# A change to a kernel

A Trainium2 kernel in Tile. Each change is traced through the code before it is run; then its result is given, and at the end why.

## The inputs

From the reference program:

~~~python
D_MODEL = 1024
BATCH = 1
SEQ = 1024
DEPTH = 1
GRID_W = 64
CTX_LEN = 256
N_HEADS = 8
QK_NOPE_DIM = 64
QK_ROPE_DIM = 32
V_HEAD_DIM = 64
QK_DIM = QK_NOPE_DIM + QK_ROPE_DIM
Q_LORA_RANK = 384
KV_LORA_RANK = 256
ROPE_BASE = 10000.0
Q_BLOCK = 128
LRU_WIDTH = 1280
LRU_BLOCKS = 10
LRU_BLOCK_W = LRU_WIDTH // LRU_BLOCKS
LRU_CONV_W = 4
LRU_C = 8.0
FFN_DIM = 2816
FFN_CONV_W = 3
EPS = 1e-6
OFF_KV = Q_LORA_RANK
OFF_KR = OFF_KV + KV_LORA_RANK
OFF_XB = OFF_KR + QK_ROPE_DIM
OFF_YB = OFF_XB + LRU_WIDTH
OFF_G = OFF_YB + LRU_WIDTH
IN_DIM = OFF_G + 2 * D_MODEL
kernel_name = "hybrid_mla_rglru_convffn_dit_block"
~~~

The reference program's inputs, by name, type and shape:

~~~text
x: float32 [1, 1024, 1024]
c: float32 [1, 1024]
ctx: float32 [1, 256, 1024]
c_ctx: float32 [1024]
w_mod: float32 [1, 1024, 6144]
b_mod: float32 [1, 6144]
norm1_g: float32 [1, 1024]
w_in: float32 [1, 1024, 5280]
b_gate: float32 [1, 2048]
q_norm_g: float32 [1, 384]
kv_norm_g: float32 [1, 256]
w_uq: float32 [1, 384, 768]
w_ukv: float32 [1, 256, 1024]
w_o_attn: float32 [1, 512, 1024]
lru_conv_w: float32 [1, 4, 1280]
lru_conv_b: float32 [1, 1280]
lru_w_a: float32 [1, 2, 10, 128, 128]
lru_b_a: float32 [1, 2, 1280]
lru_w_x: float32 [1, 2, 10, 128, 128]
lru_b_x: float32 [1, 2, 1280]
lru_lambda: float32 [1, 2, 1280]
w_o_lru: float32 [1, 1280, 1024]
w_out: float32 [1, 1024, 1024]
norm2_g: float32 [1, 1024]
w_up: float32 [1, 1024, 5632]
ffn_conv_w: float32 [1, 3, 2816]
ffn_conv_b: float32 [1, 2816]
w_down: float32 [1, 2816, 1024]
final_g: float32 [1024]
~~~

## The kernel

This version passes the check below. Parts that the changes do not touch are left out, as marked.

~~~python
from contextlib import ExitStack
from functools import partial
from itertools import islice
import numpy as np
import concourse.bass as bass
import concourse.tile as tile
from concourse import bass_isa, mybir
from concourse.masks import make_identity
F32 = mybir.dt.float32
F32R = mybir.dt.float32r
AF = mybir.ActivationFunctionType
OP = mybir.AluOpType
PSUM = bass.MemoryType.PSUM
RED = bass_isa.ReduceOp
P = 128
D = 1024
T = 1024
# ... lines 18 to 27 left out
NB = W // P
F = 2816
NF = F // P
# ... lines 31 to 34 left out
class Plan:
    def __init__(self):
        self.steps = {}
    def add(self, name, engine, cost, after, step=None):
        self.steps[name] = engine, cost, after, step
    def run(self):
        steps = self.steps
        users = {n: [] for n in steps}
        for n, (_, _, after, _) in steps.items():
            for m in after:
                users[m].append(n)
        left = {}
# ... lines 47 to 67 left out
        for step in order:
# ... lines 69 to 77 left out
_VOFF = {}
# ... lines 79 to 83 left out
class Block:
# ... lines 85 to 95 left out
    def fetch(self, src, n=D, pin=False):
        raw = self.wp.tile([P, D], F32, tag="wraw", bufs=3, name=self.name("wraw"))
        i = self.nc.sync.dma_start(raw[:, :n], src)
        if pin:
            self.tc.keep_in_program_order(i)
        return raw
# ... lines 102 to 117 left out
    def product(self, outs, wts, nk, before=lambda k: None):
# ... lines 119 to 125 left out
    def vec(self, key, j=0):
        o, _ = _VOFF[key]
        return self.vecs[:, o + j:o + j + 1]
    def run(self):
# ... lines 130 to 139 left out
        self.x2_d = [dt([P, D], f"x2d{n}") for n in range(T // P)]
# ... lines 141 to 144 left out
        with ExitStack() as ctx:
# ... lines 146 to 159 left out
            with pool("h", side="right") as hp:
                self.big = lambda n, dt=F32R: hp.tile([P, T], dt, tag="big", bufs=2 * NB, name=n)
# ... lines 162 to 190 left out
    def start(self):
# ... lines 192 to 200 left out
        with self.pool("st", side="right") as sp:
# ... lines 202 to 232 left out
            last = []
            counts = dict(w=0, k=0, x=0)
            for step in ORDER:
                what = step if step in "wk" else "x"
# ... lines 237 to 241 left out
                last = [name]
# ... lines 243 to 256 left out
            def square(g, h):
                pin(nc.scalar.activation(sq[g][h], x[g][:, 4 * h:4 * h + 4, :], AF.Square))
# ... lines 259 to 339 left out
    def rowscale(self, pool, xt, junk):
        nc = self.nc
        ss = pool.tile([P, 1], F32, tag="ss", bufs=4, name=self.name("ss"))
        nc.scalar.activation(junk, xt, AF.Square, accum_out=ss)
        sd = pool.tile([P, 1], F32, tag="sd", bufs=4, name=self.name("sd"))
        nc.scalar.activation(sd, ss, AF.Sqrt, bias=self.eps, scale=1.0 / D)
        r = pool.tile([P, 1], F32, tag="rs", bufs=4, name=self.name("rs"))
        nc.vector.reciprocal(r, sd)
        return r
# ... lines 349 to 367 left out
        nc.scalar.activation(hi, ps, AF.Copy, scale=g)
# ... lines 369 to 513 left out
    def lru(self):
# ... lines 515 to 540 left out
        with self.pool("lru") as sp, tc.manual_schedule(engines={mybir.EngineType.PE, mybir.EngineType.Activation,
# ... lines 542 to 555 left out
            def fetch():
                if todo:
                    m = todo.pop(0)
                    raws.append(self.fetch(a["wz"][m]) if m >= 0 else
                                self.fetch(a["wg"][-1 - m].rearrange("p a b -> p (a b)"), 4 * P))
# ... lines 561 to 571 left out
            def merge_gate(m):
                st = self.merge_gate(m, *ready.pop(0))
                prepare()
                nc.gpsimd.dma_start(self.gl_d[m], st)
            def conv(b, ps):
# ... lines 577 to 585 left out
                nc.scalar.activation(xh, xc, AF.Copy)
                return xc, xh, xl
            def gate(b, d, x, w, xh, xl):
                pg = pp.tile([P, 3 * 512], F32, tag="z", bufs=2, name=self.name("g"))
                outs = [(pg[:, c0:c0 + n], lambda k, p, c0=c0, n=n: (xh if p == 0 else xl)[:, c0:c0 + n]) for c0, n in SEGS]
                self.product(outs, lambda k, p: w[p][:, 2 * d + x, :], 1)
                t = T5(("ta", "tb")[x], "gate", bufs=2)
                nc.scalar.activation(t, pg[:, :A], AF.Sigmoid, bias=self.vec(("ba", "bx")[x], 2 * b + d))
                return t
            class Chain:
# ... lines 596 to 602 left out
                def less(c):
# ... lines 604 to 606 left out
                    nc.vector.scalar_tensor_tensor(s, s, 2.0, s, op0=OP.subtract, op1=OP.mult)
                def root(c):
                    nc.scalar.activation(c.s, c.s, AF.Sqrt, scale=-1.0)
                def scan(c):
                    av, u, s = c.r, c.u, c.s
                    nc.vector.tensor_tensor(u, u, s, op=OP.mult)
                    cs, ls = slice(T, A), slice(0, T)
# ... lines 614 to 621 left out
            def out(b, gy):
                so = sp.tile([P, 2, T], F32R, tag="lo", bufs=1, name=self.name("lruo"))
                self.split(gy, so[:, 0, :], so[:, 1, :])
                nc.gpsimd.dma_start(self.lru_d[b], so.bitcast(F32))
            def gate_weights(b):
                w = [sp.tile([P, 4, P], F32R, tag=t, bufs=1, name=self.name(t)) for t in ("ghi", "glo")]
                self.split(raws.pop(0)[:, :4 * P], *[t.rearrange("p a b -> p (a b)") for t in w])
                fetch()
                return w
            for _ in range(3):
                fetch()
            prepare()
            prepare()
            gy, chains = None, []
            for b in range(NB + 1):
# ... lines 637 to 641 left out
                for c in chains:
                    c.exp()
                for c in chains:
# ... lines 645 to 647 left out
                if not new:
                    merge_gate(next(rest))
                    for c in chains:
                        c.root()
                for c in chains[:1]:
                    c.scan()
                if new:
                    xc, xh, xl = conv(b, ps)
                    nc.vector.tensor_tensor(xl, xc, xh.bitcast(F32), op=OP.subtract)
                for c in chains[1:]:
# ... lines 658 to 665 left out
                for m in islice(rest, 1):
                    merge_gate(m)
                if chains:
                    gated(old, chains[0].s, chains[1].s)
                if not new:
                    out(b - 1, old)
                for _ in range(3):
# ... lines 673 to 678 left out
                if chains:
                    out(b - 1, old)
                chains = [Chain(b, d, t[2 * d], t[2 * d + 1]) for d in range(2)]
                for c in chains:
# ... lines 683 to 685 left out
            for _ in late:
                pass
    def attention(self):
# ... lines 689 to 695 left out
        halves = (slice(0, 512), slice(512, T))
# ... lines 697 to 699 left out
        class Unit:
            pass
        def keys(h):
            kt = sp.tile([QK + 1, 2, A], F32R, tag="k", bufs=2, name=f"k{h}")
            for c0, n in SEGS:
                cols = slice(c0, c0 + n)
# ... lines 706 to 708 left out
        def values(h):
            for b in range(NT // 2):
                vt = sp.tile([P, 2, P], F32R, tag="v", bufs=8, name=f"v{h}_{b}")
# ... lines 712 to 719 left out
        def unit(i):
# ... lines 721 to 723 left out
            r.own, r.oth = slice(64 * r.e, 64 * r.e + 64), slice(64 - 64 * r.e, 128 - 64 * r.e)
            r.cols = halves[r.c]
            r.k, r.v = kv[r.h]
            r.q = qs.pop(i)
# ... lines 728 to 731 left out
        def peak(r, x):
            ps = bank(f"x{r.i}_{x}")
# ... lines 734 to 748 left out
        def peak_row(r):
# ... lines 750 to 753 left out
            nc.scalar.activation(r.q[QK:, 0, :], ps[QK:QK + 1, :], AF.Copy)
        def score(r, b):
            s = r.s[b] = bank(f"s{r.i}_{b}")
# ... lines 757 to 760 left out
        def weight(r, b):
            r.p[b] = sp.tile([P, QC], F32, tag="p", bufs=4, name=f"p{r.i}_{b}")
            nc.scalar.activation(r.p[b], r.s.pop(b), AF.Exp, scale=SCALE)
            r.ph[b] = sp.tile([P, QC], F32R, tag="ph", bufs=4, name=f"ph{r.i}_{b}")
            nc.scalar.activation(r.ph[b], r.p[b], AF.Copy)
        def lower(r, b):
            r.pl[b] = sp.tile([P, QC], F32R, tag="pl", bufs=4, name=f"pl{r.i}_{b}")
            nc.vector.tensor_tensor(r.pl[b], r.p[b], r.ph[b].bitcast(F32), op=OP.subtract)
        def add(r, b):
            if b == 0:
                return
            if b == 1:
                r.acc = sp.tile([P, QC], F32, tag="acc", bufs=2, name=f"acc{r.i}")
            nc.gpsimd.tensor_tensor(r.acc, r.p[0] if b == 1 else r.acc, r.p[b], op=OP.add)
        def value(r, b):
            if b == 0:
                r.o = pp.tile([P, QC], F32, tag="o", bufs=1, name=f"o{r.i}")
            for n, pt in enumerate((r.ph, r.pl)):
                nc.tensor.matmul(r.o, r.v[b // 2][:, b % 2, :], pt.pop(b), start=(b == 0 and n == 0), stop=(b == NT - 1 and n == 1))
# ... lines 780 to 782 left out
        def total_row(r):
            nc.scalar.activation(r.acc[0:1], total(r, bank(f"sum{r.i}"))[0:1], AF.Copy)
# ... lines 785 to 787 left out
        def out_a(r):
# ... lines 789 to 791 left out
            nc.scalar.activation(r.ao, r.o[r.oth], AF.Copy)
        def out_b(r):
            nc.vector.tensor_tensor(r.ao, r.o[r.own], r.ao, op=OP.add)
        def invert(h, c0, c1):
            spread = lambda d: d[:, c0:c1].rearrange("o (p q) -> (o p) q", p=P)
            rs = sp.tile([P, T // P], F32, tag="rs", bufs=2, name=f"rs{h}_{c0}")[:, :(c1 - c0) // P]
            nc.sync.dma_start(rs, spread(self.sum_d[h]))
            late.append(lambda: nc.vector.reciprocal(rs, rs))
            def back():
# ... lines 801 to 803 left out
                rows = slice(VD * (h % 2), VD * (h % 2 + 1))
# ... lines 805 to 809 left out
        def between(j):
            x, n = ao[j], inv[j]
            for cols in halves:
                normal(j, slice(0, P), cols, nc.gpsimd)
                yield
            for cols in halves:
                nc.scalar.activation(n[:, cols].bitcast(F32R), x[:, cols], AF.Copy)
                yield
                nc.vector.tensor_tensor(x[:, cols].bitcast(F32R), x[:, cols], n[:, cols], op=OP.subtract)
                yield
            for p, t in enumerate((n, x)):
                nc.sync.dma_start(self.at_d[j][:, p, :], t)
            yield
        self.at = [None] * 4
        def outputs_load():
            for j in range(3):
                self.at[j] = [self.big(f"at{j}_{p}") for p in range(2)]
                for p in range(2):
                    nc.sync.dma_start(self.at[j][p].bitcast(F32), self.at_d[j][:, p])
            self.at[3] = [self.big(f"at3_{p}") for p in range(2)]
        def parts_of(rows, cols):
            x, (hi, lo) = ao[3][rows, cols], [t[rows, cols] for t in self.at[3]]
            nc.scalar.activation(hi, x, AF.Copy)
            nc.vector.tensor_tensor(lo, x, hi.bitcast(F32), op=OP.subtract)
# ... lines 834 to 853 left out
        def project_f(m, j):
            if m < KT:
                raws[m, j] = self.fetch(a["wol"][m][:, 5 * P * j:5 * P * (j + 1)], 5 * P)
        def project_w(m, j):
            parts[m, j] = self._load_w(None, 5 * P, raws.pop((m, j)))
            project_f(m + 1, j)
        def project(u):
# ... lines 861 to 866 left out
            k, (wp, rp) = q // 3, ((0, 0), (0, 1), (1, 0))[q % 3]
            nc.tensor.matmul(f, (hi, lo)[wp][:, k * P:(k + 1) * P], lt[5 * j + k][rp][:, g * 512:(g + 1) * 512],
# ... lines 869 to 871 left out
            if j == 1:
                cut = slice(g * 512, (g + 1) * 512)
                def evacuate():
                    if v == 2:
                        hold["gb"], hold["st"] = self.stage("gb"), self.stage("yb")
                        nc.sync.dma_start(hold["gb"], self.gl_d[KT + m])
                    gb, st = hold["gb"], hold["st"]
                    nc.scalar.activation(st[:, cut], f, AF.Copy)
# ... lines 880 to 885 left out
        clear, after = [], []
        def settle(l):
            while l:
                l.pop(0)()
        def recurrence(lo, hi):
            for n in range(lo, hi):
                for p in range(2):
                    t = self.lt[n][p] = self.big(f"l{n}_{p}")
                    tc.keep_in_program_order(nc.sync.dma_start(t.bitcast(F32), self.lru_d[n][:, p, :]))
        with tc.manual_schedule(engines={mybir.EngineType.PE, mybir.EngineType.Activation, mybir.EngineType.DVE,
                                         mybir.EngineType.Pool}):
            gate = *self.load_w(a["wz"][M_GL + 15]), self.stage("gst")
# ... lines 898 to 904 left out
            def gate_part(k):
                for j, (wp, rp) in enumerate(((0, 0), (0, 1), (1, 0))):
                    for g in range(2):
                        nc.tensor.matmul(gps[g], gate[wp][:, k * P:(k + 1) * P], self.hrhs(g)(k, rp),
# ... lines 909 to 926 left out
            for i in range(N):
# ... lines 928 to 940 left out
                for b in B5:
# ... lines 942 to 944 left out
                    if b == 0 and old is not None:
                        lower(old, NT - 1)
                    if b == 2 and old is not None:
# ... lines 948 to 950 left out
                    if b < 2 and old is not None:
# ... lines 952 to 954 left out
                    if b == 1 and old is not None:
                        out_a(old)
                    if new is not None:
                        for y in islice(pieces, PIECES[b] if b < len(PIECES) else 0):
# ... lines 959 to 966 left out
                    if b == 0 and old is not None:
                        add(old, NT - 1)
                    elif b > 0:
                        add(r, b - 1)
                    if b == 2 and old is not None:
                        total_row(old)
                    settle(after)
                    if b in (5, 8) and late:
                        late.pop(0)()
# ... lines 976 to 980 left out
                    if i == N - 1:
                        if b == 1:
                            for cols in halves:
                                normal(3, slice(0, VD), cols, nc.gpsimd)
                        if b == 2:
                            for m in range(EARLY):
                                woa[m] = self.fetch(a["woa"][m], 4 * P)
                        if b in (3, 4):
                            parts_of(slice(0, VD), halves[b - 3])
                        if b in (5, 6):
                            woa[b - 5] = self.both_parts(woa[b - 5], "wlo")
                        if b == 9:
                            normal(3, slice(VD, P), halves[0], nc.vector)
                            parts_of(slice(VD, P), halves[0])
# ... lines 995 to 1003 left out
            for k in range(3):
                raw = self.big(f"wo{k}", F32)
                nc.scalar.dma_start(raw, a["wout"][k])
                self.wo.append((raw, self.big(f"woh{k}"), self.big(f"wol{k}")))
            sums = self.fp.tile([P, 512], F32, tag="f", bufs=2, name="sums")
            early_psum()
            early(0, (0, 1))
            total(r, sums)
# ... lines 1012 to 1017 left out
            nc.vector.reciprocal(rec[r.own], sums[r.own])
# ... lines 1019 to 1024 left out
    def stage(self, n):
        return self.wp.tile([P, T], F32, tag="st", bufs=2, name=self.name(n))
    def merge_gate(self, m, hi, lo):
        st = self.stage("gst")
# ... lines 1029 to 1039 left out
    def late_mod(self, sp):
        nc, a, tc = self.nc, self.a, self.tc
        for v in range(4):
            acc = sp.tile([P, D], F32, tag="macc", bufs=2, name=f"macc{v}")
            for k in range(KT):
                w = sp.tile([P, D], F32, tag="mw", bufs=2, name=f"mw{v}_{k}")
# ... lines 1046 to 1051 left out
                yield
# ... lines 1053 to 1057 left out
    def merge(self, ctx):
        tc, nc, a = self.tc, self.nc, self.a
        self.g1r, self.g2r = (self.mp.tile([P, D], F32, name=f"g{v}r") for v in range(2))
# ... lines 1061 to 1066 left out
        with self.pool("mrg", side="right") as sp:
            ld = lambda n: sp.tile([P, D], F32, tag="ld", bufs=4, name=n)
            with tc.manual_schedule(engines=self.engines | {mybir.EngineType.SP}):
                raws = [self.fetch(a["woa"][m], 4 * P) for m in range(3, 6)]
                self.stage("place")
# ... lines 1072 to 1074 left out
                nc.gpsimd.dma_start(self.g1r, self.mod_d[0].to_broadcast([P, D]))
# ... lines 1076 to 1078 left out
    def merged(self, ctx, ld, raws):
# ... lines 1080 to 1082 left out
        def fetch():
            if todo:
                raws.append(self.fetch(*todo.pop(0)))
        def prepare(m):
            parts[m] = self.both_parts(raws.pop(0), "whi" if m in (3, 4, 7) else "wlo")
            fetch()
# ... lines 1089 to 1093 left out
        def gated(m, ps, meanwhile=lambda: None):
            ga, yb = loads[m]
            cuts = [slice(g * 512, (g + 1) * 512) for g in range(2)]
            for g, c in enumerate(cuts):
                nc.vector.tensor_tensor(ga[:, c], ga[:, c], ps[g], op=OP.mult)
            meanwhile()
            for g, c in enumerate(cuts):
# ... lines 1101 to 1108 left out
        def out_weights(k):
            if k < len(self.wo):
                raw, *w = self.wo[k]
            else:
                raw, w = raws.pop(0), (self.big(f"woh{k}"), self.big(f"wol{k}"))
            self.split(raw, *w)
            if k >= len(self.wo):
                fetch()
# ... lines 1117 to 1120 left out
        for m in range(KT):
            if m in self.ya:
                ps = self.ya[m]
            else:
                ps = [self.fp.tile([P, 512], F32, tag="f", bufs=2, name=f"ya{m}_{g}") if g and m % 2 == 1 else
                      self.app.tile([P, 512], F32, tag="s", bufs=5, name=f"ya{m}_{g}")
# ... lines 1127 to 1140 left out
    def mix(self, t, *cuts):
        if cuts[0][0] == 0:
            self.ms = [self.wp.tile([P, KT, P], F32R, tag=("whi", "wlo")[p], bufs=self.spare, name=f"ms{p}_{t}") for p in range(2)]
        g, t4 = t // 4, t % 4
        for k0, k1 in cuts:
            self.split(self.mg[g][:, k0:k1, t4 * P:(t4 + 1) * P], *[m[:, k0:k1, :] for m in self.ms])
        return self.ms
    def projected(self, ld):
# ... lines 1149 to 1155 left out
        def turned(g, xs):
            hf = self.hf[g] = self.half(f"hf{g}")
            for k in range(KT):
                ps = self.fp.tile([P, 512], F32, tag="f", bufs=2, name=f"tq{g}_{k}")
# ... lines 1160 to 1162 left out
                if g == 0:
                    hi, lo = (b[:, k, :] for b in self.b0)
                    nc.vector.tensor_copy(hi, hf[:, k, :])
                    nc.vector.tensor_tensor(lo, hf[:, k, :], hi.bitcast(F32), op=OP.subtract)
                yield
        xs, scaled, due, last = [[], []], [lambda: None], [], T // P - 1
        xt = {}
        self.setup_up()
        def load(t):
            if t <= last:
                xt[t] = ld(f"xt{t}") if t > 3 else self.big(f"xt{t}", F32)
                nc.sync.dma_start(xt[t], a["x"][t * P:(t + 1) * P, :])
        def projected(t, ps):
            scaled.pop(0)()
            tmp = self.stage("gy")
            nc.vector.tensor_tensor(tmp, ps, self.g1r, op=OP.mult)
            nc.vector.tensor_tensor(xt[t], xt[t], tmp, op=OP.add)
            nc.gpsimd.dma_start(self.x2_d[t], xt[t])
            if t == 0:
                tc.keep_in_program_order(nc.gpsimd.dma_start(self.g2r, self.mod_d[3].to_broadcast([P, D])))
            if t == last:
                for f in (0, 1):
                    self.operand(f, 2)
            r = self.rowscale(self.wp, xt[t], self.stage("junk"))
            soon = t % 4 == 3
            if soon:
                xn = self.wp.tile([P, D], F32, tag="wraw", bufs=3, name=f"xn{t}") if t < last else self.big(f"xn{t}", F32)
            xs[t // 4].append(xn if soon else xt[t])
            scaled.append(partial(nc.vector.tensor_scalar, xs[t // 4][-1], xt[t], r, None, op0=OP.mult))
            if soon:
                scaled.pop()()
                scaled.append(lambda: None)
        load(0)
        load(1)
        for t in range(T // P):
            ms = self.ms
            load(t + 2)
            if t == last - 2:
# ... lines 1201 to 1206 stand in the diff
                turns = turned(0, xs[0])
            def before(k):
                if k >= (5 if t == 4 else 0):
                    next(turns, None)
                if k == 5 and due:
                    due.pop()()
# ... lines 1213 to 1220 stand in the diff
                due.pop()()
        self.ps_ctx.close()
        self.upp = self.ps_ctx.enter_context(self.pool("up_ps", space=PSUM))
        for f in (0, 1):
            self.times(f, 1)
        p1 = self.stage("p1")
# ... lines 1227 to 1238 stand in the diff
            next(turns)
            h0, h1 = self.hf
            if k < 4:
                nc.vector.tensor_tensor(h0[:, k, :], h1[:, k, :], h0[:, k, :], op=OP.subtract)
            else:
                nc.vector.tensor_tensor(h1[:, k - 4, :], h1[:, k, :], h1[:, k - 4, :], op=OP.subtract)
            if 0 < k < 5:
                self.right_parts(5, k - 1)
            self.times(k // 4, 2, (k % 4,))
            if k > 5:
                self.operand(k - 6, 5)
# ... lines 1250 to 1263 stand in the diff
        raw = (self.rg if i in (5, 4) else self.ra)[f]
        return raw[:, 512:] if i in (2, 3, 4) else raw[:, :512]
    def wsum(self, f, i, by=None):
        by = self.nc.vector if by is None else by
        a, g, s3 = self.ra[f], self.rg[f], self.s3[f]
        a11, a12, a21, a22 = a[:, :512], a[:, 512:], g[:, :512], g[:, 512:]
        out, x, y, op = {7: (s3, a11, a21, OP.subtract), 5: (a21, a21, a22, OP.add),
                         6: (a11, a21, a11, OP.subtract), 3: (a12, a12, a11, OP.subtract)}[i]
        by.tensor_tensor(out, x, y, op=op)
    def high(self, f, i):
        tag = ("whi", "wlo")[f] if f < 2 else {1: "whi", 4: "whi", 6: "wlo", 3: "wlo"}.get(i, "op")
        if tag == "op":
            t = self.ups.tile([P, D], F32R, tag="op", bufs=3, name=f"op{f}_{i}")
        else:
            t = self.wp.tile([P, D], F32R, tag=tag, bufs=self.spare, name=f"op{f}_{i}")
        self.op[f, i] = t[:, :512], t[:, 512:]
        self.nc.scalar.activation(t[:, :512], self.left(f, i), AF.Copy)
    def low(self, f, i):
        hi, lo = self.op[f, i]
        self.nc.vector.tensor_tensor(lo, self.left(f, i), hi.bitcast(F32), op=OP.subtract)
# ... lines 1284 to 1286 left out
    def right(self, i, k, p):
# ... lines 1288 to 1290 left out
    def right_parts(self, i, k):
        h0, h1 = self.hf
        if k % 2 == 0:
            self.bt[i, k // 2] = [self.big(f"b{i}_{k}_{p}") for p in range(2)]
        src = {5: h0, 6: h0, 7: h1}[i][:, k, :] if i > 4 else {4: h0, 3: h1}[i][:, 4 + k, :]
        self.split(src, *[self.right(i, k, p) for p in range(2)])
    def bank(self, f, i):
        n = f, {1: 0, 2: 0, 4: 0, 6: 1, 7: 1, 5: 2, 3: 2}[i]
        if n not in self.banks:
            self.banks[n] = self.upp.tile([P, 512], F32, tag="u", bufs=6, name=f"u{n[0]}_{n[1]}")
        return self.banks[n]
    def times(self, f, i, ks=range(4)):
        ps, w = self.bank(f, i), self.op[f, i]
        first, final = i in (1, 6, 5, 4), i in (2, 7, 3, 4)
        for k in ks:
            for j, (wp, rp) in enumerate(((0, 0), (0, 1), (1, 0))):
                self.nc.tensor.matmul(ps, w[wp][:, k * P:(k + 1) * P], self.right(i, k, rp), start=(first and k == 0 and j == 0),
                                      stop=(final and k == 3 and j == 2), skip_group_check=True)
    def c_first(self, f):
        self.nc.scalar.activation(self.p1[f], self.bank(f, 1), AF.Copy)
    def c_11(self, f):
        self.nc.scalar.activation(self.c[f][:, :512], self.bank(f, 1), AF.Copy)
# ... lines 1313 to 1318 left out
    def c_22(self, f):
        self.c_sum(self.pg[f][:, 512:], self.p1[f], self.bank(f, 5))
    def c_21(self, f):
        self.c_sum(self.pg[f][:, :512], self.p1[f], self.bank(f, 4))
# ... lines 1323 to 1325 left out
    def e_center(self, f):
        self.ta = self.stage("ta")
# ... lines 1328 to 1330 left out
        stt(ta[:, 1:], c[:, :T - 1], self.vec("fw", 3 * f), ta[:, 1:], op0=OP.mult, op1=OP.add)
        stt(ta[:, :T - 1], c[:, 1:], self.vec("fw", 3 * f + 2), ta[:, :T - 1], op0=OP.mult, op1=OP.add)
    def e_silu(self, f):
        self.nc.scalar.activation(self.ta, self.ta, AF.Silu)
# ... lines 1335 to 1354 stand in the diff
            self.nc.sync.dma_start(self.wd[e], self.a["wdn"][2 * k + e])
# ... lines 1356 to 1380 stand in the diff
                self.c[f] = cp.tile([P, T], F32, tag="c", bufs=2, name=f"c{f}")
                self.pg[f] = (cp if f % 4 < 2 else self.ups).tile([P, T], F32, tag="pg", bufs=2, name=f"pg{f}")
            def fetch_up(f):
                if f < NF:
                    self.ra[f] = self.fetch(a["wup"][f])
            def fetch_gate(f):
                if f < NF:
                    self.rg[f] = self.stage("graw2") if f == 2 else self.ups.tile([P, D], F32, tag="graw", bufs=1, name=f"graw{f}")
                    nc.sync.dma_start(self.rg[f], a["wup"][NF + f])
                    self.s3[f] = self.g1r[:, f % 2 * 512:f % 2 * 512 + 512]
            def right(i):
                for k in range(4):
                    self.right_parts(i, k)
            def first_sum(f):
# ... lines 1395 to 1407 stand in the diff
            both(self.times, 5)
            both(self.operand, 6)
            right(6)
            both(self.times, 6)
            both(self.operand, 7)
            for k in range(4):
                if k > 1:
                    self.c_u2(k - 2)
                self.right_parts(7, k)
            both(self.times, 7)
# ... lines 1418 to 1427 stand in the diff
            self.f_ctx.close()
            self.ups = ups_ctx.enter_context(self.pool("up"))
            fetch_up(3)
            high(2, 1)
# ... lines 1432 to 1435 left out
            wsum(2, 7)
            wsum(2, 5)
            wsum(2, 6)
# ... lines 1439 to 1441 left out
            high(2, 5)
            high(2, 2)
            self.e_sides(0)
            self.e_silu(0)
# ... lines 1446 to 1452 stand in the diff
            low(2, 4)
            for f in range(2, NF):
                n = f + 1
# ... lines 1456 to 1463 stand in the diff
                wsum(f, 3)
                high(f, 3)
                self.c_12(f - 1)
                self.e_center(f - 1)
# ... lines 1468 to 1478 left out
                    high(n, 1)
                if f > 2:
                    self.c_u2(f)
                if new:
# ... lines 1483 to 1509 stand in the diff
                if new:
                    low(n, 2)
                    high(n, 7)
# ... lines 1513 to 1518 stand in the diff
                low(n, 7)
                low(n, 4)
            down = Down(self)
            for n in range(3):
                down.fetch(n)
# ... lines 1524 to 1527 left out
            down.prepare(1)
            self.e_center(f)
            down.prepare(2)
            self.e_sides(f)
# ... lines 1532 to 1539 stand in the diff
            with self.pool("x2") as xp, self.pool("dn_ps", space=PSUM) as pp:
                down.run(xp, pp)
class Down:
    ORDER = 1, 6, 2, 5, 7, 3, 4
    AHEAD, REST, PAIRS = 3, 5, NF // 2
    def __init__(self, b):
        self.b, self.nc = b, b.nc
        self.steps = [(i, k) for i in self.ORDER for k in range(self.PAIRS)]
        self.raws, self.parts, self.xp = {}, {}, None
    def fetch(self, n):
        if n < len(self.steps):
# ... lines 1551 to 1564 stand in the diff
        first, final = i in (1, 6, 5, 7), i in (2, 3, 4, 6)
# ... lines 1566 to 1622 stand in the diff
        for n in range(last):
            i, k = self.steps[n]
            if n:
                self.prepare(n + self.AHEAD)
            if k == 0 and n:
# ... lines 1628 to 1637 stand in the diff
            step()
        for n in range(last + self.AHEAD, len(self.steps)):
            self.prepare(n)
# ... lines 1641 to 1656 stand in the diff
        k, m = w.shape
        return f(w.reshape(k // P, P, m // P, P).transpose(2, 1, 0, 3))
    def col(v):
# ... lines 1660 to 1665 left out
    a["wz"] = tiles(np.concatenate([w_in[:, o_kv:o_kr], w_in[:, :o_kv], w_in[:, o_xb:]], axis=1)).reshape(-1, P, D)
# ... lines 1667 to 1680 left out
    a["woa"] = tiles(i["w_o_attn"][0]).reshape(KT, P, 4 * P)
    a["wol"] = tiles(i["w_o_lru"][0]).reshape(KT, P, W)
    a["wout"] = f(i["w_out"][0].reshape(KT, P, D))
    a["wup"] = tiles(i["w_up"][0]).reshape(2 * NF, P, D)
    a["wdn"] = f(i["w_down"][0].reshape(NF, P, D))
# ... lines 1686 to 1691 left out
    parts = {
# ... lines 1693 to 1697 left out
        "fw": i["ffn_conv_w"][0].reshape(3, NF, P).transpose(2, 1, 0).reshape(P, 3 * NF),
        "fb": col(i["ffn_conv_b"][0]), "c": c2,
    }
    a["vecs"] = f(np.concatenate([parts[k] for k, _ in _VECS], axis=1))
# ... lines 1702 to 1720 left out
~~~

## The check

Each version is built for the chip and then run in the instruction-level simulator with its race detector on. The run must end, and the outputs must be finite and agree with the reference within bounds. A version can fail by a data race, a semaphore race, a deadlock, NaN or inf, wrong values, a read of memory that it has not written, or a refusal by the build. The simulator fills memory that was never written with NaN and refuses most reads of bytes that still belong to an earlier tile. Tile gives a tile its slot at its first write; tiles of one tag take their slots in the order in which the code first writes them, while other ready work may be reordered; a deadlock over slots is found when the kernel is built. The race detector takes semaphore waits and drains, with what follows from them, as order. Queue order serves between TensorE's matmuls and transposes, except in the row-tile case below; on another engine it does not order a compute instruction's write after an earlier compute instruction's read, whatever the distance. It also counts as data races, when nothing orders them, two engines on one PSUM bank and 32-partition quadrant, reads included; two matmuls from different row tiles of one tiling mode into one bank and quadrant; and two Pool instructions in which different Q7 cores both read or both write the same 16 partitions, the cores being counted from each operand's start partition. A wait on an engine's compute instruction covers its earlier compute instructions. Most reads of SBUF or PSUM bytes last written under another tensor's name are refused, padding included.

## Change 1, to the kernel above

~~~diff
--- before.py
+++ after.py
@@ -1201,6 +1201,8 @@
                 self.ra[0], self.ra[1] = self.fetch(a["wup"][0]), self.fetch(a["wup"][1])
             if t == last - 1:
                 self.rg[0] = self.fetch(a["wup"][NF])
+                self.rg[1] = self.big("g1raw", F32)
+                nc.sync.dma_start(self.rg[1], a["wup"][NF + 1])
             ps = pp.tile([P, D], F32, tag="z", bufs=3, name=f"yo{t}")
             outs = [(ps[:, c0:c0 + n], lambda k, p, c0=c0, n=n: wt[k][p][:, c0:c0 + n]) for c0, n in SEGS[:2]]
             if t == 4:
@@ -1213,8 +1215,13 @@
                 if k == 3 and t < last:
                     self.mix(t + 1, (0, 8))
                 elif k == 3:
+                    s3 = self.big("s3", F32)
                     for f in (0, 1):
                         self.operand(f, 1)
+                        self.s3[f] = s3[:, f * 512:(f + 1) * 512]
+                elif k in (4, 6) and t == last:
+                    for i in (7, 5, 6):
+                        self.wsum(k // 2 - 2, i)
             self.product(outs, lambda k, p: ms[p][:, k, :], KT, before)
             due.append(partial(projected, t, ps))
             if t != 4:
@@ -1227,12 +1234,6 @@
         for f in (0, 1):
             self.p1[f] = p1[:, f * 512:(f + 1) * 512]
             self.c_first(f)
-        self.rg[1] = self.stage("g1raw")
-        nc.sync.dma_start(self.rg[1], a["wup"][NF + 1])
-        for f in (0, 1):
-            self.s3[f] = self.g1r[:, f * 512:(f + 1) * 512]
-            for i in (7, 5, 6, 3):
-                self.wsum(f, i, nc.gpsimd)
         nc.scalar.activation(self.wp.tile([P, 1], F32, tag="ss", bufs=4, name="warm"), self.eps, AF.Silu)
         turns = turned(1, xs[1])
         for k in range(KT):
@@ -1250,14 +1251,16 @@
     def setup_up(self):
         self.ra, self.rg, self.s3, self.op, self.banks, self.p1, self.c, self.pg, self.bt = ({} for _ in range(9))
         self.ups = None
-        quarters = lambda n: [self.tc.dram_tile([P, 512], F32, name=f"{n}{k}") for k in range(NF // 2)]
         tiles = lambda n: [self.tc.dram_tile([P, T], F32, name=f"{n}{k}") for k in range(NF // 2)]
         first, second = (lambda l: [t[:, :512] for t in l]), (lambda l: [t[:, 512:] for t in l])
-        self.a65, self.a34, self.b57, self.b43 = (tiles(n) for n in ("da65", "da34", "db57", "db43"))
-        self.left_d = {1: quarters("da1"), 2: quarters("da2"), 7: quarters("da7"), 6: first(self.a65), 5: second(self.a65),
-                       3: first(self.a34), 4: second(self.a34)}
-        self.right_d = {1: quarters("db1"), 2: quarters("db2"), 6: quarters("db6"), 5: first(self.b57), 7: second(self.b57),
-                        4: first(self.b43), 3: second(self.b43)}
+        self.a11 = [self.tc.dram_tile([P, 512], F32, name=f"da1_{k}") for k in range(NF // 2)]
+        self.a24, self.a67, self.a35, self.b57, self.b46 = (tiles(n) for n in ("da24", "da67", "da35", "db57", "db46"))
+        self.left_d = {1: self.a11, 2: first(self.a24), 4: second(self.a24), 6: first(self.a67), 7: second(self.a67),
+                       3: first(self.a35), 5: second(self.a35)}
+        wd = self.a["wdn"]
+        even, odd = [wd[f] for f in range(0, NF, 2)], [wd[f] for f in range(1, NF, 2)]
+        self.right_d = {1: first(even), 2: first(odd), 3: second(odd), 5: first(self.b57), 7: second(self.b57),
+                        4: first(self.b46), 6: second(self.b46)}
     def left(self, f, i):
         if i == 7:
             return self.s3[f]
@@ -1335,20 +1338,21 @@
     def e_gated(self, f):
         g = self.pg[f]
         self.nc.vector.tensor_tensor(g, g, self.ta, op=OP.mult)
-    def e_quarter(self, f):
-        self.nc.sync.dma_start(self.left_d[1 + f % 2][f // 2], self.pg[f][:, :512])
+    def e_store(self, f):
+        if f % 2 == 0:
+            self.nc.gpsimd.dma_start(self.a11[f // 2], self.pg[f][:, :512])
+        else:
+            self.nc.gpsimd.dma_start(self.a24[f // 2], self.pg[f])
     def e_sums(self, k):
-        nc, (x, y) = self.nc, (self.pg.pop(f) for f in (2 * k, 2 * k + 1))
-        s3 = self.stage("s3")[:, :512]
+        nc, (x, y) = self.nc, (self.pg[f] for f in (2 * k, 2 * k + 1))
         a11, a21, a12, a22 = x[:, :512], x[:, 512:], y[:, :512], y[:, 512:]
-        tt, sub = nc.gpsimd.tensor_tensor, OP.subtract
-        tt(s3, a11, a21, op=sub)
-        nc.gpsimd.dma_start(self.left_d[7][k], s3)
-        tt(a21, a21, a22, op=OP.add)
-        tt(a11, a21, a11, op=sub)
-        nc.gpsimd.dma_start(self.a65[k], x)
+        tt, sub = nc.vector.tensor_tensor, OP.subtract
+        yield tt(a22, a21, a22, op=OP.add)
+        yield tt(a21, a11, a21, op=sub)
+        tt(a11, a22, a11, op=sub)
+        yield nc.gpsimd.dma_start(self.a67[k], x)
         tt(a12, a12, a11, op=sub)
-        nc.gpsimd.dma_start(self.a34[k], y)
+        yield nc.gpsimd.dma_start(self.a35[k], y)
     def w_fetch(self, k):
         self.wd = [self.ups.tile([P, D], F32, tag="wdr", bufs=2, name=f"wdr{2 * k + e}") for e in range(2)]
         for e in range(2):
@@ -1356,25 +1360,18 @@
     def w_sums(self, k):
         nc, (x, y) = self.nc, self.wd
         b11, b12, b21, b22 = x[:, :512], x[:, 512:], y[:, :512], y[:, 512:]
-        tt, sub = nc.gpsimd.tensor_tensor, OP.subtract
-        tt(x, x, self.g2r, op=OP.mult)
-        nc.gpsimd.dma_start(self.right_d[1][k], b11)
-        tt(y, y, self.g2r, op=OP.mult)
-        nc.gpsimd.dma_start(self.right_d[2][k], b21)
-        tt(b11, b12, b11, op=sub)
+        tt, sub = nc.vector.tensor_tensor, OP.subtract
+        yield tt(b11, b12, b11, op=sub)
         tt(b12, b22, b12, op=sub)
-        nc.gpsimd.dma_start(self.b57[k], x)
+        yield nc.gpsimd.dma_start(self.b57[k], x)
+        yield tt(b22, b22, b11, op=sub)
         tt(b21, b21, b22, op=sub)
-        tt(b21, b21, b11, op=OP.add)
-        nc.gpsimd.dma_start(self.b43[k], y)
-        tt(b11, b22, b11, op=sub)
-        nc.gpsimd.dma_start(self.right_d[6][k], b11)
+        yield nc.gpsimd.dma_start(self.b46[k], y)
     def channel_mixer(self):
         tc, nc, a = self.tc, self.nc, self.a
         right_ctx, ups_ctx = ExitStack(), ExitStack()
         with tc.manual_schedule(engines=self.engines | {mybir.EngineType.SP, mybir.EngineType.Pool}):
             cp = right_ctx.enter_context(self.pool("cpg", side="right"))
-            chains = {3: 0, 5: 1, 7: 2, 9: 3, 11: 4, 12: 5, 13: 6, 15: 7, 17: 8, 19: 9, 21: 10}
             h0, h1 = self.hf
             high, low, wsum = self.high, self.low, self.wsum
             def new_cpg(f):
@@ -1395,13 +1392,18 @@
                 new_cpg(f)
                 self.p1[f] = self.pg[f][:, :512]
                 self.c_first(f)
+            sums = {}
+            def two(what, k):
+                if (what, k) not in sums:
+                    sums[what, k] = (self.e_sums if what == "a" else self.w_sums)(k)
+                for _ in islice(sums[what, k], 2):
+                    pass
             def both(step, *args):
                 for f in (0, 1):
                     step(f, *args)
+            tt = nc.vector.tensor_tensor
             for k in range(4):
-                nc.gpsimd.tensor_tensor(h0[:, k, :], h1[:, 4 + k, :], h0[:, k, :], op=OP.subtract)
-            for k in range(4):
-                nc.gpsimd.tensor_tensor(h0[:, 4 + k, :], h0[:, 4 + k, :], h0[:, k, :], op=OP.subtract)
+                tt(h0[:, k, :], h1[:, 4 + k, :], h0[:, k, :], op=OP.subtract)
             for f in (0, 1):
                 new_cpg(f)
                 self.c_11(f)
@@ -1418,10 +1420,13 @@
             both(self.operand, 4)
             fetch_up(2)
             fetch_gate(2)
+            for k in range(4):
+                tt(h0[:, 4 + k, :], h0[:, 4 + k, :], h0[:, k, :], op=OP.subtract)
             right(4)
             both(self.c_u3)
             both(self.c_22)
             both(self.times, 4)
+            both(wsum, 3)
             both(self.operand, 3)
             right(3)
             both(self.times, 3)
@@ -1446,7 +1451,7 @@
             low(2, 5)
             high(2, 7)
             self.e_gated(0)
-            self.e_quarter(0)
+            self.e_store(0)
             low(2, 2)
             low(2, 7)
             high(2, 4)
@@ -1456,8 +1461,8 @@
                 new = n < NF
                 fetch_gate(n)
                 fetch_up(n + 1)
-                if f in chains:
-                    self.w_fetch(chains[f])
+                if f % 2 == 0:
+                    self.w_fetch(f // 2 - 1)
                 self.times(f, 1)
                 if f == 2:
                     first_sum(f)
@@ -1483,27 +1488,25 @@
                     wsum(n, 7)
                 if f > 2:
                     self.e_gated(f - 1)
-                    self.e_quarter(f - 1)
+                    self.e_store(f - 1)
                 self.times(f, 2)
                 if new:
                     wsum(n, 5)
                     high(n, 5)
                     low(n, 1)
+                two(*(("w", "a")[f % 2], f // 2 - 1))
                 self.times(f, 7)
                 self.c_11(f)
                 if f == 2:
                     self.e_silu(1)
                     self.e_gated(1)
-                    self.e_quarter(1)
-                if f % 2 == 0:
-                    self.e_sums(f // 2 - 1)
-                if f in chains:
-                    self.w_sums(chains[f])
+                    self.e_store(1)
                 if new:
                     wsum(n, 6)
                     high(n, 2)
                     high(n, 6)
                     low(n, 5)
+                two(*(("a", "w")[f % 2], f // 2 - 1))
                 self.times(f, 4)
                 self.c_u3(f)
                 self.c_22(f)
@@ -1513,6 +1516,7 @@
                     low(n, 6)
                 self.times(f, 3)
                 if not new:
+                    self.w_fetch(NF // 2 - 1)
                     break
                 self.c_21(f)
                 high(n, 4)
@@ -1532,8 +1536,9 @@
             down.prepare(3)
             self.e_silu(f)
             self.e_gated(f)
-            self.e_quarter(f)
-            self.e_sums(NF // 2 - 1)
+            self.e_store(f)
+            for what in "waaw":
+                two(what, NF // 2 - 1)
             ups_ctx.close()
             self.b_ctx.close()
             right_ctx.close()
@@ -1551,14 +1556,14 @@
             i, k = self.steps[n]
             b = self.b
             raw = self.raws[n] = (b.wp.tile([P, D], F32, tag="wraw", bufs=3, name=f"dr{n}") if self.xp is None else
-                                  self.xp.tile([P, D], F32, tag="dr", bufs=5, name=f"dr{n}"))
+                                  self.xp.tile([P, D], F32, tag="dr", bufs=4, name=f"dr{n}"))
             self.nc.sync.dma_start(raw[:, :512], b.left_d[i][k])
             self.nc.sync.dma_start(raw[:, 512:], b.right_d[i][k])
     def prepare(self, n):
         if n < len(self.steps):
             self.parts[n] = [self.b.big(f"dp{n}_{p}") for p in range(2)]
             self.b.split(self.raws.pop(n), *self.parts[n])
-            self.fetch(n + (3 if self.xp is None else 5))
+            self.fetch(n + (3 if self.xp is None else 4))
     def times(self, n, t):
         i, k = self.steps[n]
         parts, ps = self.parts[n], self.bank[i][t]
@@ -1566,57 +1571,55 @@
         for j, (lp, rp) in enumerate(((0, 0), (0, 1), (1, 0))):
             self.nc.tensor.matmul(ps, parts[lp][:, t * P:(t + 1) * P], parts[rp][:, 512:], start=(first and k == 0 and j == 0),
                                   stop=(final and k == self.PAIRS - 1 and j == 2), skip_group_check=True)
-    def out(self, t):
-        b, nc, x = self.b, self.nc, self.x2[t]
-        o = self.xp.tile([P, D], F32, tag="o", bufs=2, name=f"o{t}")
-        r = b.rowscale(b.wp, x, b.stage("junk"))
-        nc.vector.scalar_tensor_tensor(o, x, r, b.g1r, op0=OP.mult, op1=OP.mult)
-        nc.sync.dma_start(b.out[t * P:(t + 1) * P, :], o)
-    def half_square(self, t, c):
-        b = self.b
-        s = self.xp.tile([P, 1], F32, name=f"ss{t}_{c}")
-        junk = b.stage("junk")[:, :512]
-        self.nc.scalar.activation(junk, self.x2[t][:, c * 512:(c + 1) * 512], AF.Square, accum_out=s)
-        return s
     def run(self, xp, pp):
         b, nc = self.b, self.nc
         self.xp = xp
-        for n in range(7, 9):
+        for n in range(7, 8):
             self.fetch(n)
         tile = lambda n: pp.tile([P, 512], F32, name=n)
         one = [tile(f"da{t}") for t in range(4)]
         two = [tile(f"db{t}") if t < 2 else b.fp.tile([P, 512], F32, tag="f", bufs=2, name=f"db{t}") for t in range(4)]
         self.bank = {1: one, 2: one, 7: one, 4: one, 6: two, 5: two, 3: two}
-        x2 = self.x2 = [xp.tile([P, D], F32, name=f"x2_{t}") for t in range(T // P)]
+        y = [xp.tile([P, D], F32, name=f"y{t}") for t in range(T // P)]
         u = xp.tile([P, 4, 512], F32, name="u")
+        x2 = {}
         tt = nc.vector.tensor_tensor
         left, right = slice(0, 512), slice(512, D)
-        def add(t, c, y):
-            x = x2[t][:, c]
-            tt(x, x, y, op=OP.add)
+        def fetch_x(t):
+            x2[t] = xp.tile([P, D], F32, tag="x2", bufs=3, name=f"x2_{t}")
+            nc.sync.dma_start(x2[t], b.x2_d[t])
+        def residual(t, c, x):
+            tt(x, x, b.g2r[:, c], op=OP.mult)
+            tt(x, x, x2[t][:, c], op=OP.add)
+        def square(t, c):
+            s = xp.tile([P, 1], F32, name=f"ss{t}_{c.start}")
+            junk = b.stage("junk")
+            nc.scalar.activation(junk[:, c], y[t][:, c], AF.Square, accum_out=s)
+            return s
+        def scaled(t, r, cuts):
+            o = xp.tile([P, D], F32, tag="o", bufs=2, name=f"o{t}")
+            for c in cuts:
+                nc.vector.scalar_tensor_tensor(o[:, c], y[t][:, c], r, b.g1r[:, c], op0=OP.mult, op1=OP.mult)
+                nc.sync.dma_start(b.out[t * P:(t + 1) * P, c], o[:, c])
         def after(i):
             for t in range(4):
-                if i == 1:
-                    yield lambda: nc.scalar.activation(u[:, t, :], one[t], AF.Copy)
-                if i == 6:
-                    yield lambda: tt(u[:, t, :], u[:, t, :], two[t], op=OP.add)
-                if i == 2:
-                    yield lambda: add(t, left, one[t])
-                if i == 5:
-                    yield lambda: add(4 + t, right, two[t])
-                if i == 7:
-                    yield lambda: add(4 + t, right, one[t])
-                if i == 3:
-                    yield lambda: add(t, right, two[t])
+                yield {1: lambda: nc.scalar.activation(u[:, t, :], one[t], AF.Copy),
+                       6: lambda: tt(u[:, t, :], u[:, t, :], two[t], op=OP.add),
+                       2: lambda: nc.scalar.activation(y[t][:, left], one[t], AF.Copy),
+                       5: lambda: tt(y[4 + t][:, right], u[:, t, :], two[t], op=OP.add),
+                       7: lambda: tt(y[4 + t][:, right], y[4 + t][:, right], one[t], op=OP.add),
+                       3: lambda: tt(y[t][:, right], u[:, t, :], two[t], op=OP.add)}[i]
+            if i != 3:
+                return
+            whole = slice(0, D)
             for t in range(4):
-                if i == 2:
-                    yield lambda: (add(t, right, u[:, t, :]), add(4 + t, left, u[:, t, :]))
-                if i == 5:
-                    yield lambda: add(4 + t, right, u[:, t, :])
-                if i == 7:
-                    yield lambda: self.ss.update({t: self.half_square(4 + t, 1)})
-                if i == 3:
-                    yield lambda: self.out(t)
+                yield lambda: fetch_x(t)
+                yield lambda: residual(t, whole, y[t])
+                yield lambda: scaled(t, b.rowscale(b.wp, y[t], b.stage("junk")), (whole,))
+            for t in range(4):
+                yield lambda: fetch_x(4 + t)
+                yield lambda: residual(4 + t, right, y[4 + t][:, right])
+                yield lambda: (residual(4 + t, left, u[:, t, :]), self.ss.update({t: square(4 + t, right)}))
         self.ss = {}
         pending = iter(())
         last = len(self.steps) - self.REST
@@ -1628,10 +1631,8 @@
                 pending = after(self.ORDER[self.ORDER.index(i) - 1])
             for t in range(4):
                 self.times(n, t)
-            for step in islice(pending, 2):
+            for step in islice(pending, 4):
                 step()
-            if n < 8:
-                nc.sync.dma_start(x2[n], b.x2_d[n])
             if n == 8:
                 nc.sync.dma_start(b.g1r, b.a["rows"][4:5].to_broadcast([P, D]))
         for step in pending:
@@ -1641,16 +1642,14 @@
         for t in range(4):
             for n in range(last, len(self.steps)):
                 self.times(n, t)
-            add(4 + t, left, one[t])
-            x = x2[4 + t]
-            s = self.half_square(4 + t, 0)
+            x = y[4 + t][:, left]
+            tt(x, one[t], b.g2r[:, left], op=OP.mult)
+            tt(x, x, u[:, t, :], op=OP.add)
+            s = square(4 + t, left)
             nc.vector.tensor_scalar(self.ss[t], self.ss[t], 1.0 / D, EPS, op0=OP.mult, op1=OP.add)
             nc.scalar.activation(s, s, AF.Sqrt, bias=self.ss[t], scale=1.0 / D)
             nc.vector.reciprocal(s, s)
-            o = xp.tile([P, D], F32, tag="o", bufs=2, name=f"o{4 + t}")
-            for c in (left, right):
-                nc.vector.scalar_tensor_tensor(o[:, c], x[:, c], s, b.g1r[:, c], op0=OP.mult, op1=OP.mult)
-                nc.sync.dma_start(b.out[(4 + t) * P:(5 + t) * P, c], o[:, c])
+            scaled(4 + t, s, (left, right))
 def layout(i):
     f = np.ascontiguousarray
     def tiles(w):
~~~

### Trace

**Step 1. The diff, hunk by hunk.**
- `projected` loop: `rg[1]` becomes a `big` tile, loaded by sync at t = last-1.
- `before`: `s3` becomes a `big` tile at t = last, k = 3. `wsum` 7, 5, 6 run on Vector at k = 4 and 6.
- After the loop: the Pool `wsum` calls, the `g1raw` stage tile and the `g1r`-backed s3 are removed.
- `setup_up`: new DRAM tiles a11, a24, a67, a35, b57, b46. Right operands 1, 2, 3 read `wdn` directly.
- `e_store`, `e_sums`, `w_sums`: sums go to Vector, as generators. Stores go to the gpsimd queue.
- `channel_mixer`: `two`, the h0 sums on Vector with the second set later, `both(wsum, 3)` later, and a `w_fetch` every even f.
- `Down`: `dr` 5 to 4 slots, `y` tiles, `x2` tag with 3 slots, and g2r applied to the result.

**Step 2. Does early `wsum` destroy an operand still needed?** `left` gives 1 = ra left (a11), 2 = ra right (a12), 5 = rg left, 4 = rg right. `self.operand(f, 1)` is issued at k = 3, and `wsum(f, 6)`, which overwrites a11, at k = 4 (f = 0) and k = 6 (f = 1), since `k // 2 - 2` gives 0 and 1. `operand(f, 2)` comes in `projected(last)`, popped after the product, and reads a12. Only `wsum 3` alters a12, and it now sits in the mixer before `both(self.operand, 3)`. By then a11 still holds S2. Nothing is overwritten early.

**Step 3. Are there `big` slots for g1raw and s3?** The tag has 2*NB = 20 slots. `wt` takes 16 and xt0..xt3 take 4. `turned(0)` advances at t = 4 for k = 5, 6, 7 and at t = 5 for five more, so its eight turns finish before t = 6. From t = 6 four slots can come free, and g1raw, s3 and xn7 take three. After the product the 16 weight slots are released. Each right operand built by `right_parts` needs four tiles (k = 0 and 2, two parts each). No cycle over slots appears.

**Step 4. Stage and wraw slots.** `wraw` holds ra0, ra1, rg0. `fetch_up(2)` needs one of them: rg0's last reader is `operand(0, 4)`, printed before it. ra0 and ra1 live until `operand 3`, as they did. `st` loses g1raw, so graw2 has a slot beside p1.

**Step 5. The h sums.** Before the mixer h0[k] = B12-B11 and h1[k] = B22-B12. `h0[k] = h1[4+k] - h0[k]` gives T2 = B22-T1 for `right(6)`. The later loop makes h0[4+k] = B21-T2 before `right(4)`, while `right(6)` and `right(7)` read only indices 0..3. T2 is not changed in between. This order is equivalent.

**Step 6. Left sums for the down product.** x = (a11, a21), y = (a12, a22). `a22 = a21 + a22` is S1; `a21 = a11 - a21` is S3; `a11 = a22 - a11` is S2. x goes to a67 as (S2, S3), matching 6 first, 7 second. `a12 = a12 - a11` is S4, so y goes to a35 as (S4, S1), matching 3 and 5. The raw a11 and (a12, a22) were stored by `e_store`, matching 1, 2, 4.

**Step 7. Right sums.** b11 = b12-b11 (T1), b12 = b22-b12 (T3) while b22 is still raw; b57 = (T1, T3). Then b22 = T2 and b21 = B21-T2 = -T4; b46 = (-T4, T2), matching 4 and 6. Raw B11, B21, B22 come from even-left, odd-left and odd-right of `wdn`, matching 1, 2, 3.

**Step 8. Generator trips.** Each generator has four yields; `two` takes two per call. f = 2: w0 first half, then a0 first half, after `e_store(1)`. f = 3: a0 second, w0 second. f = 10: w4, a4; pg[8] and pg[9] are ready because `e_store(9)` precedes. f = 21: a9, w9 second halves, then `w_fetch(10)` before `break`. At the end "waaw" completes k = 10 after `e_store(21)`. `islice` stops at the fourth yield, and nothing follows it. All four stores are issued.

**Step 9. Is a pg or wdr slot reused too early?** pg[4] takes a slot from pg[0]/pg[1]; their last sums are at f = 3's first `two`. pg[6] follows pg[2], finished at f = 5. The hidden line that calls `new_cpg` for f > 2 is not shown; the printed order leaves room. wdr is refetched at f = 4, after w0's last store at f = 3. `self.wd` is read at the generator's first advance, after its own fetch. The in-place Vector writes follow the gpsimd stores of the same bytes in code order, and Tile tracks that write after read.

**Step 10. Down accumulation.** Order 1, 6, 2, 5, 7, 3, 4; starts at 1, 6, 5, 7. u = P1, then U2 = P1+P6. one after 2 = P1+P2, giving y[t] left. two after 5 = P5, so y[4+t] right = U2+P5. 7 restarts one after its read during 5, and y[4+t] right gains P7. 3 adds to P5: y[t] right = U2+P5+P3. 4 carries -T4: one = P7-P4, added to u for the last quadrant. All four blocks match the Winograd form. Each evacuation has four steps, taken on the first trip of the next index, in the other bank set.

**Step 11. Late-bound lambdas?** The dictionary lambdas capture t, but `for step in islice(pending, 4): step()` calls each before the generator moves on. After 3 there are 4+12+12 = 28 steps: six trips of 4 for n = 66..71, the rest in `for step in pending`.

**Step 12. Gate and norm.** `residual` computes x*g2r + x2 on y[t], on y[4+t] right and on u. The tail adds one*g2r + u, giving gate times C21 plus the residual. `ss[t]` is the right square of 4+t, `s` the left one. g1r is reloaded at n = 8, before any `scaled`. The tail multiply has one PSUM and one SBUF input, which is legal for Vector: the Trainium skill's "PSUM — Partial Sum Buffer" allows at most one PSUM tensor input.

**Step 13. Fetch counts.** Steps 0..6 are fetched before `run`, 7 at its start; `prepare(4)` fetches 8 and `prepare(7)` pops 7 before fetching 11. Four `dr` slots suffice. `x2` has three slots, and each earlier tile has finished its residuals before the fourth fetch.

**Step 14. Space.** The pool goes from 68 to 76 KiB plus small tiles. The pools closed before it include `up` (op 12, graw 4, wdr 8, pg 8) and `cpg` (16), plus whatever `b_ctx` holds. What `b_ctx` holds is left out, so the total cannot be formed; the printed part raises no conflict.

**Step 15. Weighing.** No printed line gives a fault. The riskiest new access is the in-place rewrite of a11 and a22 in pg after their raw stores; the `e_store` then `two` order closes it. The remaining doubts are the unseen space total and the hidden `new_cpg` site. The forecast is a pass.

Verdict before the run: it passes the check (chance of passing: 80 in 100).

### Result

The version passed the check.

## Why change 1 passed

A near version produced NaN or inf:

~~~text
NonfiniteError: db460_9218 has 65536 nan elements, 100%
~~~

From that version to this one:

~~~diff
--- before.py
+++ after.py
@@ -1350,9 +1350,8 @@
         yield tt(a22, a21, a22, op=OP.add)
         yield tt(a21, a11, a21, op=sub)
-        yield tt(a11, a22, a11, op=sub)
-        nc.gpsimd.dma_start(self.a67[k], x)
-        yield tt(a12, a12, a11, op=sub)
-        nc.gpsimd.dma_start(self.a35[k], y)
-        yield
+        tt(a11, a22, a11, op=sub)
+        yield nc.gpsimd.dma_start(self.a67[k], x)
+        tt(a12, a12, a11, op=sub)
+        yield nc.gpsimd.dma_start(self.a35[k], y)
     def w_fetch(self, k):
         self.wd = [self.ups.tile([P, D], F32, tag="wdr", bufs=2, name=f"wdr{2 * k + e}") for e in range(2)]
@@ -1364,10 +1363,9 @@
         tt, sub = nc.vector.tensor_tensor, OP.subtract
         yield tt(b11, b12, b11, op=sub)
-        yield tt(b12, b22, b12, op=sub)
-        nc.gpsimd.dma_start(self.b57[k], x)
+        tt(b12, b22, b12, op=sub)
+        yield nc.gpsimd.dma_start(self.b57[k], x)
         yield tt(b22, b22, b11, op=sub)
-        yield tt(b21, b21, b22, op=sub)
-        nc.gpsimd.dma_start(self.b46[k], y)
-        yield
+        tt(b21, b21, b22, op=sub)
+        yield nc.gpsimd.dma_start(self.b46[k], y)
     def channel_mixer(self):
         tc, nc, a = self.tc, self.nc, self.a
~~~

It could most easily have broken in the generators. `two` runs `for _ in islice(sums[what, k], 2)`, and each `(what, k)` gets two calls: one on even `f` and one on odd `f`, or "waaw" for the last pair. That makes four advances, and code after the fourth `yield` never runs.

In this version `w_sums` has four yields, the last being `yield nc.gpsimd.dma_start(self.b46[k], y)`. `e_sums` likewise ends with `yield nc.gpsimd.dma_start(self.a35[k], y)`. The store is issued while the yield's expression is evaluated, so the fourth advance includes it.

The near version had five yields in each. `yield tt(b21, b21, b22, op=sub)` was the fourth, and `nc.gpsimd.dma_start(self.b46[k], y)` stood behind it, waiting for a fifth advance that no call made. `right_d` 4 and 6 read `b46`, so `Down.fetch` loaded unwritten DRAM. The message names `db460`, which is the `db46` tile with k = 0. Its 65536 elements are 128 x 512, one half of that tile, all NaN. The stores to `a35` were skipped in the same way, though the message does not name them.

The rule comes from the code (Python generator semantics) together with the stated NaN fill.

On a chip. No chip run of this version is shown, and a pass in the simulator leaves that open.

The trace in hindsight. The forecast was right. Step 8 decided it: four yields, two per call, two calls for each k, with the stop at the fourth yield after its store was issued. Steps 6 and 7 settle which halves those stores feed. Recounting gives 28 steps after index 3, six trips from 66 to 71, and 68 against 76 KiB, all as written. One slip without consequence stands in step 1: it lists `b57` among the new DRAM tiles, but the kernel before the change already had `self.b57` with the same name and the same two halves. 

Step 15 ranked the in-place rewrite of `pg` as riskiest; the near version's run shows that the count in step 8 was the place that broke. Step 3 did not place the `b0` tiles. Step 9 rested on the hidden `new_cpg` call, and step 14 left the space total open. The pass settles those doubts for build and simulator.

To carry over. When work is split into generators advanced by a fixed `islice` count, count the yields against all advances made, and check that every store is issued no later than the last advance, because code behind that yield is silently skipped.
